# A change to a kernel

A Trainium2 kernel in raw Bass. Each change is traced through the code before it is run; then its result is given, and at the end why.

## The inputs

From the reference program:

~~~python
D_MODEL = 1024
BATCH = 1
SEQ = 512
DEPTH = 1
DEC_BATCH = 1
DEC_SEQ = 512
PAST_LEN = 128
GRID_W = 64
ROPE_THETA = 10000.0
Q_BLOCK = 128
RMS_EPS = 1e-6
GQA_HEADS = 8
GQA_KV_HEADS = 2
GQA_HEAD_DIM = 64
MLA_HEADS = 8
MLA_Q_LORA = 256
MLA_KV_LORA = 128
MLA_NOPE = 64
MLA_ROPE = 32
MLA_V = 64
D_GQA_OUT = GQA_HEADS * GQA_HEAD_DIM
D_MLA_OUT = MLA_HEADS * MLA_V
D_MIX = D_GQA_OUT + D_MLA_OUT
IN_SPLITS = (
    GQA_HEADS * GQA_HEAD_DIM,
    GQA_KV_HEADS * GQA_HEAD_DIM,
    GQA_KV_HEADS * GQA_HEAD_DIM,
    MLA_Q_LORA,
    MLA_KV_LORA,
    MLA_ROPE,
)
D_IN = sum(IN_SPLITS)
N_EXPERTS = 16
CAPACITY_FACTOR = 2
D_FF_EXPERT = 1024
kernel_name = "hybrid_gqa_mla_ec_moe_encoder"
_drawn_inputs = setup_inputs
def setup_inputs(seed: int = 0) -> dict:
    key = jax.random.key(seed)
    ks = jax.random.split(key, 24)
    f32 = jnp.float32
    def nrm(k, shape, fan_in):
        return jax.random.normal(k, shape, f32) * (fan_in ** -0.5)
    def gain(k, n):
        return 1.0 + 0.02 * jax.random.normal(k, (n,), f32)
    return {
        'x_prompt': jax.random.normal(ks[0], (BATCH, SEQ, D_MODEL), f32),
        'x_sample': jax.random.normal(ks[1], (DEC_BATCH, DEC_SEQ, D_MODEL), f32),
        'norm_attn': gain(ks[2], D_MODEL),
        'w_in': nrm(ks[3], (D_MODEL, D_IN), D_MODEL),
        'gqa_q_norm': gain(ks[4], GQA_HEAD_DIM),
        'gqa_k_norm': gain(ks[5], GQA_HEAD_DIM),
        'mla_q_a_norm': gain(ks[6], MLA_Q_LORA),
        'mla_w_uq': nrm(ks[7], (MLA_Q_LORA, MLA_HEADS * (MLA_NOPE + MLA_ROPE)), MLA_Q_LORA),
        'mla_q_nope_norm': gain(ks[8], MLA_NOPE),
        'mla_q_pe_norm': gain(ks[9], MLA_ROPE),
        'mla_kv_a_norm': gain(ks[10], MLA_KV_LORA),
        'mla_w_ukv': nrm(ks[11], (MLA_KV_LORA, MLA_HEADS * (MLA_NOPE + MLA_V)), MLA_KV_LORA),
        'mla_k_nope_norm': gain(ks[12], MLA_NOPE),
        'mla_k_pe_norm': gain(ks[13], MLA_ROPE),
        'out_norm_a': gain(ks[14], D_GQA_OUT),
        'out_norm_b': gain(ks[15], D_MLA_OUT),
        'w_o': nrm(ks[16], (D_MIX, D_MODEL), D_MIX),
        'norm_ffn': gain(ks[17], D_MODEL),
        'w_router': nrm(ks[18], (D_MODEL, N_EXPERTS), D_MODEL),
        'w_gate': nrm(ks[19], (N_EXPERTS, D_MODEL, D_FF_EXPERT), D_MODEL),
        'w_up': nrm(ks[20], (N_EXPERTS, D_MODEL, D_FF_EXPERT), D_MODEL),
        'w_down': nrm(ks[21], (N_EXPERTS, D_FF_EXPERT, D_MODEL), D_FF_EXPERT),
    }
def setup_inputs(seed=0):
    import zlib
    import numpy as np
    out = dict(_drawn_inputs(seed))
    spreads = {}
    factors = {'gqa_q_norm': 4.338,
     'gqa_k_norm': 3.893,
     'mla_q_a_norm': 3.763,
     'mla_q_nope_norm': 4.543,
     'mla_q_pe_norm': 6.606,
     'mla_k_nope_norm': 4.623,
     'mla_k_pe_norm': 7.026,
     'out_norm_a': 4.165,
     'out_norm_b': 4.308,
     'norm_ffn': 4.272}
    for name, (base, spread) in spreads.items():
        noise = np.random.default_rng([zlib.crc32(name.encode()), seed]).standard_normal(out[name].shape)
        drawn = base * np.exp(spread * noise) if base else spread * noise
        out[name] = __import__('jax').numpy.asarray(drawn.astype(out[name].dtype))
    for name, factor in factors.items():
        out[name] = (out[name] * factor).astype(out[name].dtype)
    return out
~~~

## The kernel

This version passes the check below. Parts that the changes do not touch are left out, as marked.

~~~python
from contextlib import ExitStack
import numpy as np
import concourse.bass as bass
from concourse import mybir
F32 = mybir.dt.float32
F32R = mybir.dt.float32r
U32 = mybir.dt.uint32
ALU = mybir.AluOpType
ACT = mybir.ActivationFunctionType
AX = mybir.AxisListType
P = 128
BANK = 512
EPS = 1e-6
SETS, SEQ, D = 2, 512, 1024
GRID_W, ROPE_THETA = 64, 10000.0
TS = SEQ // P
T = SETS * TS
KD = D // P
QH, KVH, HD = 8, 2, 64
MH, Q_LORA, KV_LORA, NOPE, PE_D, VD = 8, 256, 128, 64, 32, 64
QK = NOPE + PE_D
C_K = QH * HD
C_V = C_K + KVH * HD
C_CQ = C_V + KVH * HD
C_CKV = C_CQ + Q_LORA
C_KPE = C_CKV + KV_LORA
D_IN = C_KPE + PE_D
UQ = MH * QK
UKV = MH * (NOPE + VD)
KB = NOPE + PE_D + VD
HEADS = QH + MH
GROUP = QH // KVH
O_PARTS = [(0, QH), (QH, QH + MH // 2), (QH + MH // 2, HEADS)]
EXPERTS, FF = 16, 1024
# ... lines 35 to 40 left out
G_ATTN, G_QA, G_KVA, G_OUT, G_QN, G_KN, G_ROWS = 0, 8, 10, 11, 19, 20, 21
# ... lines 42 to 44 left out
def rotary_tables():
    out = []
    for rot in (HD, PE_D):
        half = rot // 2
        inv = (ROPE_THETA ** (-np.arange(0, half, 2, dtype=np.float32) / half)).astype(np.float32)
        row = np.repeat(np.arange(SEQ // GRID_W, dtype=np.float32), GRID_W)
# ... lines 51 to 71 left out
class Steps:
    def __init__(self, engine, sem):
        self.engine, self.sem, self.n = engine, sem, 0
    def did(self, instruction):
        instruction.then_inc(self.sem, 1)
        self.n += 1
    def wait(self):
        self.engine.wait_ge(self.sem, self.n)
def build(nc, a, out):
# ... lines 81 to 89 left out
    with ExitStack() as ctx:
        sb = lambda name, shape, dt=F32: ctx.enter_context(nc.sbuf_tensor(name, shape, dt))
        ps = ctx.enter_context(nc.psum_tensor("ps", [P, 8, BANK], F32))
# ... lines 93 to 97 left out
        k["gq"] = sb("gq", [P, TS, 2, HD])
        k["gk"] = sb("gk", [P, TS, 2, HD])
        k["gqp"] = sb("gqp", [P, TS, 2, PE_D])
        k["gkp"] = sb("gkp", [P, TS, 2, PE_D])
        k["gcol"] = sb("gcol", [P, G_ROWS])
# ... lines 103 to 117 left out
        rows = Map(arena)
        pj = rows("pj", [P, TS, D_IN])
        q_rows = rows("q_rows", [P, TS, MH, QK])
        kv_rows = rows("kv_rows", [P, TS, MH, KB])
# ... lines 122 to 185 left out
        wo = {}
# ... lines 187 to 229 left out
        o_stored = ctx.enter_context(nc.semaphore("o_stored"))
        wo_loaded = ctx.enter_context(nc.semaphore("wo_loaded"))
# ... lines 232 to 235 left out
def project(phase, a, x_dram, k, tp, w, att, pj, q_rows, kv_rows, w_raw, uq_raw, ukv_raw, ps, banks, pj_dram, q_dram, kv_dram):
    x, xhi, xlo, chi, clo, sq, ra, small = (tp[n] for n in ("x", "xhi", "xlo", "chi", "clo", "sq", "ra", "small"))
    sqk, sqq = tp["sqk"], tp["sqq"]
    heads = QH + KVH
    LAST = T - 1
# ... lines 241 to 243 left out
    ssk, rsk = small[:, 48:48 + MH], small[:, 56:56 + MH]
    ssb, rsb = small[:, 64:64 + 2 * MH], small[:, 80:80 + 2 * MH]
# ... lines 246 to 250 left out
    rows_ready, mla_ready = sem("rows_ready"), sem("mla_ready")
# ... lines 252 to 255 left out
    whi_done, wlo_done = sem("whi_done"), sem("wlo_done")
    ssx_done, rx_done = sem("ssx_done"), sem("rx_done")
    xt_ready, xhi_done, xlo_done = sem("xt_ready"), sem("xhi_done"), sem("xlo_done")
    lat_done, lat_squared, proj_done, row_copied, row_squared = (
        sem(n) for n in ("lat_done", "lat_squared", "proj_done", "row_copied", "row_squared"))
# ... lines 261 to 263 left out
    ukv_done, kv_done = sem("ukv_done"), sem("kv_done")
    stat_l, stat_a, stat_k, stat_b = sem("stat_l"), sem("stat_a"), sem("stat_k"), sem("stat_b")
    rl_done, ra_done, rk_done, rb_done = sem("rl_done"), sem("ra_done"), sem("rk_done"), sem("rb_done")
# ... lines 267 to 269 left out
    def sync_program(sp):
# ... lines 271 to 273 left out
        for row, name, n in ((G_ATTN, "norm_attn", D), (G_QA, "mla_q_a_norm", Q_LORA),
                             (G_KVA, "mla_kv_a_norm", KV_LORA), (G_OUT, "out_norm_a", C_K),
                             (G_OUT + C_K // P, "out_norm_b", MH * VD)):
            sp.dma_start(tp["grow"][row:row + n // P, :], a[name].rearrange("(r c) -> r c", c=P)).then_inc(gains_loaded, 16)
        for row, name in ((G_QN, "mla_q_nope_norm"), (G_KN, "mla_k_nope_norm")):
            sp.dma_start(tp["grow"][row:row + 1, 0:NOPE], a[name].rearrange("(r c) -> r c", r=1)).then_inc(gains_loaded, 16)
# ... lines 280 to 286 left out
        for t in range(2, T):
# ... lines 288 to 291 left out
            if u >= 0:
                sp.wait_ge(rows_ready, u + 1)
                sp.dma_start(pj_dram[:, u, :], pj[:, u, 0:C_CQ]).then_inc(pj_stored[u], 16)
                sp.wait_ge(mla_ready, u + 1)
                sp.dma_start(q_dram[:, u, :], q_rows[:, u].rearrange("p h c -> p (h c)")).then_inc(mla_stored[u], 16)
                sp.dma_start(kv_dram[:, u, :], kv_rows[:, u].rearrange("p h c -> p (h c)")).then_inc(mla_stored[u], 16)
# ... lines 298 to 304 left out
        sp.wait_ge(proj_done, T)
        sp.dma_start(qB[:].rearrange("p t h c -> p t (h c)"), q_dram).then_inc(mla_back, 16)
        sp.dma_start(kvB[:].rearrange("p t h c -> p t (h c)"), kv_dram).then_inc(mla_back, 16)
    def gpsimd_program(pool):
        steps = Steps(pool, psteps)
# ... lines 310 to 312 left out
        steps.wait()
# ... lines 314 to 322 left out
        def inverse_root(dst, src, scale, done):
            steps.did(pool.tensor_scalar(src, src, scale, EPS, ALU.mult, ALU.add))
            steps.wait()
            pool.tensor_tensor(dst, src, k["minus_half"][:, 0:src.shape[1]], ALU.pow).then_inc(done, 1)
        def mean(src, at):
            steps.did(pool.tensor_tensor(src, src, k["invn"][:, at:at + src.shape[1]], ALU.mult))
            steps.wait()
# ... lines 330 to 339 left out
        def query_roots(u):
            pool.wait_ge(stat_b, u + 1)
            mean(ssb, STATS)
            inverse_root(rsb, ssb, 1.0, rb_done)
        def key_roots(u):
            pool.wait_ge(stat_k, u + 1)
            inverse_root(rsk, ssk, 1.0 / NOPE, rk_done)
        x_root(0)
        x_root(1)
# ... lines 349 to 356 stand in the diff
            if t >= 1:
                key_roots(t - 1)
                if t + 1 < T:
                    x_root(t + 1)
        row_roots(LAST)
        return query_roots, key_roots
    def tensor_program(pe):
# ... lines 364 to 366 left out
        def x_transposes(t):
            pe.wait_ge(x_loaded[t % 2], 16 * (t // 2 + 1))
            if t:
                pe.wait_ge(xlo_done, 2 * t)
# ... lines 371 to 384 left out
        def queries(u):
            pe.wait_ge(clo_done, u + 1)
            if u:
                pe.wait_ge(kv_done, 3 * u)
            for n in range(2):
                dst = u_ps[:, n * BANK:n * BANK + half]
                for i in range(2):
                    for lhs, rhs in ((chi, "uqhi"), (chi, "uqlo"), (clo, "uqhi")):
                        last = pe.matmul(dst, lhs[:, i, :], w[rhs][:, i, n * half:(n + 1) * half],
                                         start=(i == 0 and rhs == "uqhi" and lhs is chi), stop=(i == 1 and lhs is clo))
            last.then_inc(uq_done, 1)
        def keys_values(u):
# ... lines 397 to 410 left out
        def project_latents(t):
            pe.wait_ge(xlo_done, 2 * t + 2)
# ... lines 413 to 418 left out
            for c in range(KD):
                chunk(t, c, groups[1])
        def project_keys_values(t):
# ... lines 422 to 427 stand in the diff
                x_transposes(1)
            if c % 4 == 0:
                pe.wait_ge(xlo_done, c // 4 + 1)
            pe.wait_ge(wlo_done, c + 1)
            latent = chunk(0, c, groups[0])
            if c == KD - 1:
                latent.then_inc(lat_done, 1)
# ... lines 435 to 446 stand in the diff
            else:
                keys_values(t - 1)
                if t + 1 < T:
# ... lines 450 to 458 stand in the diff
            for i in range(KD):
                act.wait_ge(w_loaded[i], 16)
# ... lines 461 to 466 stand in the diff
                               scale=k["gcol"][:, G_QA + i:G_QA + i + 1]).then_inc(whi_done, 1)
            act.activation(w["ukvhi"][:], ukv_raw[:], ACT.Copy, scale=k["gcol"][:, G_KVA:G_KVA + 1]).then_inc(whi_done, 1)
        def x_high(t):
            act.wait_ge(x_loaded[t % 2], 16 * (t // 2 + 1))
            for b in range(2):
                act.wait_ge(xt_ready, 2 * t + b + 1)
                if t >= 2 and b == 0:
                    act.wait_ge(proj_done, t - 1)
                act.activation(xhi[t % 2][:, 4 * b:4 * b + 4, :], xt_ps[b].rearrange("p (a c) -> p a c", a=4),
                               ACT.Copy).then_inc(xhi_done, 1)
# ... lines 477 to 482 left out
        def latent_rows(t):
            act.wait_ge(lat_done, t + 1)
            act.wait_ge(rx_done, t + 1)
# ... lines 486 to 492 stand in the diff
            act.wait_ge(lat_copied, t + 1)
            act.activation(sq[:, C_CQ:D_IN], pj[:, t % TS, C_CQ:D_IN], ACT.Square).then_inc(lat_squared, 1)
        def latents_high(u):
# ... lines 496 to 498 left out
            act.activation(chi[:], c_ps.rearrange("p (a c) -> p a c", a=3), ACT.Copy).then_inc(chi_done, 1)
        def queries(u):
            act.wait_ge(uq_done, u + 1)
            if u >= TS:
                act.wait_ge(mla_stored[u - TS], 32)
            act.activation(q_rows[:, u % TS].rearrange("p (n h) c -> p n (h c)", n=2),
                           ps[:, 6:8, 0:half], ACT.Copy).then_inc(q_copied, 1)
            if u:
                act.wait_ge(stat_b, u)
            act.activation(sqq[:].rearrange("p (n c) -> p n c", n=2), ps[:, 6:8, 0:half], ACT.Square).then_inc(q_copied, 1)
        def rows(t):
            act.wait_ge(proj_done, t + 1)
            act.wait_ge(ssx_done, min(t + 2, T))
            act.wait_ge(stat_a, t)
            act.activation(pj[:, t % TS, 0:C_CQ], row_ps, ACT.Copy, scale=rx[:, t:t + 1]).then_inc(row_copied, 1)
            act.wait_ge(row_copied, t + 1)
            act.activation(sq[:, 0:C_V], pj[:, t % TS, 0:C_V], ACT.Square).then_inc(row_squared, 1)
        def keys_values(u):
            act.wait_ge(ukv_done, u + 1)
            nope = u_ps.rearrange("p (h c) -> p h c", h=MH)[:, :, 0:NOPE]
            value = u_ps.rearrange("p (h c) -> p h c", h=MH)[:, :, NOPE:NOPE + VD]
            if u:
                act.wait_ge(stat_k, u)
            act.activation(sqk[:].rearrange("p (h c) -> p h c", h=MH), nope, ACT.Square).then_inc(kv_done, 1)
            act.activation(kv_rows[:, u % TS, :, 0:NOPE], nope, ACT.Copy).then_inc(kv_done, 1)
            act.activation(kv_rows[:, u % TS, :, QK:KB], value, ACT.Copy).then_inc(kv_done, 1)
# ... lines 525 to 530 stand in the diff
            latent_rows(t)
            if t == 1:
                latents_high(0)
                x_high(2)
                queries(0)
                keys_values(0)
            else:
                keys_values(t - 1)
# ... lines 539 to 547 stand in the diff
            return col.unsqueeze(2).to_broadcast([P, n, m])
        def rotate(rows_ap, heads, rot, tab_ap, tmp):
            v = rows_ap.rearrange("p h (a b q) -> p h a b q", a=2, b=2)
            tv = tmp.rearrange("p (h a b q) -> p h a b q", h=heads, a=2, b=2)
            sin = tab_ap[:, 1, :].rearrange("p (a b q) -> p a b q", a=2, b=2)
            for b in range(2):
                for i in range(2):
                    steps.did(dve.tensor_tensor(tv[:, :, i, b, :], v[:, :, i, 1 - b, :],
                                                sin[:, i, b, :].unsqueeze(1).to_broadcast([P, heads, rot // 4]), ALU.mult))
            steps.wait()
            steps.did(dve.tensor_tensor(rows_ap, rows_ap, tab_ap[:, 0, :].unsqueeze(1).to_broadcast([P, heads, rot]), ALU.mult))
            steps.wait()
            return dve.tensor_tensor(rows_ap, rows_ap, tmp.rearrange("p (h c) -> p h c", h=heads), ALU.add)
        def split_weights():
            for i in range(KD):
                gain = k["gcol"][:, G_ATTN + i:G_ATTN + i + 1]
                dve.wait_ge(whi_done, 2 * i + 1)
                dve.scalar_tensor_tensor(out=w["latlo"][:, i, :], in0=w_raw[:, i, C_CQ:D_IN], scalar=gain,
                                         in1=w["lathi"][:, i, :].bitcast(F32), op0=ALU.mult, op1=ALU.subtract)
# ... lines 567 to 572 stand in the diff
                                         in1=w["uqhi"][:, i, :].bitcast(F32), op0=ALU.mult, op1=ALU.subtract).then_inc(wlo_done, 1)
            dve.wait_ge(whi_done, 2 * KD + 3)
            dve.scalar_tensor_tensor(out=w["ukvlo"][:], in0=ukv_raw[:], scalar=k["gcol"][:, G_KVA:G_KVA + 1],
                                     in1=w["ukvhi"][:].bitcast(F32), op0=ALU.mult, op1=ALU.subtract).then_inc(wlo_done, 1)
        def tables():
            dve.wait_ge(tables_loaded, 5 * 16)
            at = 0
            for name, rot, c0 in (("gq", HD, 0), ("gk", HD, 0), ("gqp", PE_D, 2 * HD), ("gkp", PE_D, 2 * HD)):
# ... lines 581 to 591 left out
            steps.wait()
        dve.wait_ge(gt_ready, 1)
        dve.tensor_copy(k["gcol"][:], ps[:, 5, 0:G_ROWS]).then_inc(gcol_ready, 1)
        dve.wait_ge(gcol_ready, 1)
        dve.tensor_scalar(k["gcol"][:, G_QN:G_QN + 1], k["gcol"][:, G_QN:G_QN + 1], float(QK) ** -0.5, None,
                          ALU.mult).then_inc(gcol_ready, 1)
        def x_low(t):
            for b in range(2):
                dve.wait_ge(xhi_done, 2 * t + b + 1)
                cols = slice(4 * b, 4 * b + 4)
                dve.tensor_tensor(xlo[t % 2][:, cols, :], xt_ps[b].rearrange("p (a c) -> p a c", a=4),
                                  xhi[t % 2][:, cols, :].bitcast(F32), ALU.subtract).then_inc(xlo_done, 1)
# ... lines 604 to 607 left out
        def latent_stats(t):
            dve.wait_ge(lat_squared, t + 1)
            steps.did(dve.tensor_reduce(ssl[:, 0:1], sq[:, C_CQ:C_CKV], AX.X, ALU.add))
            steps.did(dve.tensor_reduce(ssl[:, 1:2], sq[:, C_CKV:C_KPE], AX.X, ALU.add))
            dve.tensor_reduce(ssl[:, 2:3], sq[:, C_KPE:D_IN], AX.X, ALU.add).then_inc(stat_l, 1)
        def latent_norms(t):
            row = pj[:, t % TS, :]
            dve.wait_ge(rl_done, t + 1)
            steps.did(dve.tensor_scalar(row[:, C_CKV:C_KPE], row[:, C_CKV:C_KPE], rsl[:, 1:2], None, ALU.mult))
            dve.tensor_scalar(row[:, C_CQ:C_CKV], row[:, C_CQ:C_CKV], rsl[:, 0:1], None, ALU.mult).then_inc(c_normed, 1)
            steps.did(dve.tensor_scalar(row[:, C_KPE:D_IN], row[:, C_KPE:D_IN], rsl[:, 2:3], None, ALU.mult))
        def row_stats(t):
            dve.wait_ge(row_squared, t + 1)
            dve.tensor_reduce(ssa, sq[:, 0:C_V].rearrange("p (h c) -> p h c", h=heads), AX.X, ALU.add).then_inc(stat_a, 1)
        def row_norms(t):
            qk = pj[:, t % TS, 0:C_V].rearrange("p (h c) -> p h c", h=heads)
# ... lines 624 to 640 stand in the diff
            steps.did(dve.tensor_reduce(ssb[:, 0:MH], squares[:, :, 0:NOPE], AX.X, ALU.add))
            dve.tensor_reduce(ssb[:, MH:2 * MH], squares[:, :, NOPE:QK], AX.X, ALU.add).then_inc(stat_b, 1)
# ... lines 643 to 665 stand in the diff
        tables()
# ... lines 667 to 680 stand in the diff
                latent_norms(t)
# ... lines 682 to 690 stand in the diff
def attend(phase, project_signals, a, k, att, wo, ps, banks, o_rows, o_stored, wo_loaded):
    rows_ready, mla_ready, kv_done, proj_done, row_copied, pj_back, mla_back, xlo_done, clo_done = (
        project_signals[n] for n in ("rows_ready", "mla_ready", "kv_done", "proj_done", "row_copied", "pj_back", "mla_back",
                                     "xlo_done", "clo_done"))
    STEPS = 8
# ... lines 696 to 702 stand in the diff
    for g in range(ALL):
        h = g % HEADS
        if h >= QH or h % GROUP == 0:
            preps.append(("k", g))
        key_of[g] = sum(1 for kind, _ in preps if kind == "k") - 1
        preps.append(("q", g))
    prep_index = {p: n for n, p in enumerate(preps)}
    due = {}
    for kind, g in preps:
# ... lines 712 to 721 left out
    wo_hi, wo_scaled, wo_lo = sem("wo_hi"), sem("wo_scaled"), sem("wo_lo")
    def rows_of(g):
        return att["rows"][g // HEADS]
    def value_of(g):
        pj, _, kv_rows = rows_of(g)
# ... lines 727 to 731 left out
    def wait_for_rows(engine, g):
# ... lines 733 to 736 left out
        elif g == HEADS:
            engine.wait_ge(rows_ready, T)
        elif g == HEADS + QH:
            engine.wait_ge(mla_ready, T)
    def pair_cols(u):
        return slice(u % 2 * P, (u % 2 + 1) * P)
    def sync_program(sp):
        for s in range(SETS):
            for h0, h1 in O_PARTS:
                cols = slice(h0 * VD, h1 * VD)
                sp.wait_ge(o_done, HEADS * s + h1)
                sp.dma_start(o_rows[TS * s:TS * (s + 1), :, cols].rearrange("t p d -> p t d"),
                             att["rows"][s][0][:, :, cols]).then_inc(o_stored, 16)
            if s == 0:
                sp.wait_ge(o_stored, 16 * len(O_PARTS))
                for i in range(KD // 2):
                    if i >= 2:
                        sp.wait_ge(wo_lo, 2 * (i - 1))
                    sp.dma_start(wo["raw"][:, 2 * (i % 2):2 * (i % 2) + 2, :],
                                 a["w_o"].rearrange("(k p) n -> p k n", p=P)[:, 2 * i:2 * i + 2, :]).then_inc(wo_loaded, 16)
# ... lines 757 to 765 stand in the diff
        keys = [g for kind, g in preps if kind == "k"]
        pool.wait_ge(proj_done, T)
        for n, g in enumerate(keys):
            wait_for_rows(pool, g)
            if n >= 2:
                pool.wait_ge(pv_done, TS // 2 * keys[n - 1])
            v = att["v"][n % 2]
            pool.tensor_copy(v[:, :, 0, :], value_of(g)).then_inc(vhi_done, 1)
            pool.wait_ge(vhi_done, n + 1)
            pool.tensor_tensor(v[:, :, 1, :], value_of(g), v[:, :, 0, :].bitcast(F32), ALU.subtract).then_inc(vlo_done, 1)
            if n == 0:
                query_roots(T - 1)
# ... lines 778 to 784 stand in the diff
            h = g % HEADS
            if kind == "k":
                wait_for_rows(pe, g)
            if n:
                pe.wait_ge(prep_lo, n)
            for i in range(TS):
                if h < QH:
                    c = h * HD if kind == "q" else C_K + h // GROUP * HD
                    src, dst = pj[:, i, c:c + HD], ps[0:HD, PREP, i * P:(i + 1) * P]
                else:
                    src = q_rows[:, i, h - QH, :] if kind == "q" else kv_rows[:, i, h - QH, 0:QK]
                    dst = ps[0:QK, PREP, i * P:(i + 1) * P]
                last = pe.transpose(dst, src, k["ident"][:])
            last.then_inc(prep_ready, 1)
# ... lines 799 to 823 left out
        def values(m):
            g, qi = units[2 * m]
            pe.wait_ge(ptlo_done, 2 * m + 2)
            if qi == 0:
                pe.wait_ge(vlo_done, key_of[g] + 1)
                if g == 0:
                    pe.wait_ge(kv_done, 3 * T)
# ... lines 831 to 841 left out
        def transpose_output(g):
            pe.wait_ge(ot_added, g + 1)
            if g:
                pe.wait_ge(o_done, g)
# ... lines 846 to 853 stand in the diff
            for kind, g in due.get(u, []):
                prepare(kind, g)
            if u < NU:
                scores(u)
            if 0 <= u - 3 < NU:
                transpose_probs(u - 3)
            if u >= 10 and (u - 10) % TS == 0:
# ... lines 861 to 867 stand in the diff
            act.wait_ge(prep_ready, n + 1)
            if kind == "q":
                dst = qhi[g % 2]
                if g >= 2:
                    act.wait_ge(score_ready, TS * (g - 1))
            else:
                dst = khi[key_of[g] % 2]
                if key_of[g] >= 2:
                    act.wait_ge(score_ready, TS * (g - 1))
            src = ps[:, PREP, :]
            if h < QH and kind == "q":
                act.activation(dst[0:HD, :], src[0:HD, :], ACT.Copy, scale=float(HD) ** -0.5).then_inc(prep_hi, 1)
            elif h < QH:
                act.activation(dst[0:HD, :], src[0:HD, :], ACT.Copy)
                act.activation(dst[HD:P, :], src[0:HD, :], ACT.Copy).then_inc(prep_hi, 1)
# ... lines 883 to 890 stand in the diff
                act.wait_ge(pv_done, TS // 2 * (g + 1))
                if g:
                    act.wait_ge(ot_added, g)
                act.activation(otv[:], ps[VD:P, OT_BANK, :], ACT.Copy).then_inc(ot_copied, 1)
            for kind, g in due.get(u, []):
                prepare(kind, g)
# ... lines 897 to 903 left out
            if u == 2:
                keys_values(T - 1)
            if 0 <= u - 3 < NU:
                v = u - 3
                act.wait_ge(pt_ready, v + 1)
                if v >= 4:
# ... lines 910 to 921 stand in the diff
            dve.wait_ge(prep_hi, n + 1)
            src = ps[:, PREP, :]
            if h < QH and kind == "q":
                dst = qhi[g % 2]
                dve.scalar_tensor_tensor(out=dst[HD:P, :], in0=src[0:HD, :], scalar=float(HD) ** -0.5,
                                         in1=dst[0:HD, :].bitcast(F32), op0=ALU.mult, op1=ALU.subtract).then_inc(prep_lo, 1)
            elif h < QH:
                kk = key_of[g] % 2
                for part in (slice(0, HD), slice(HD, P)):
                    last = dve.tensor_tensor(klo[kk][part, :], src[0:HD, :], khi[kk][part, :].bitcast(F32), ALU.subtract)
                last.then_inc(prep_lo, 1)
            else:
                hi, lo = (qhi[g % 2], qlo[g % 2]) if kind == "q" else (khi[key_of[g] % 2], klo[key_of[g] % 2])
# ... lines 935 to 942 stand in the diff
                dve.wait_ge(ot_copied, g + 1)
                if g:
                    dve.wait_ge(o_ready, g)
                dve.tensor_tensor(ot[:], ps[0:VD, OT_BANK, :], otv[:], ALU.add).then_inc(ot_added, 1)
# ... lines 947 to 958 left out
            if u >= 10 and (u - 10) % TS == 0:
                g = (u - 10) // TS
                h = g % HEADS
                pj, rsum = rows_of(g)[0], att["rsum"][:, g % 2, :]
                dve.wait_ge(exp_done, TS * (g + 1))
                dve.reciprocal(rsum, att["sum"][:, TS * g:TS * (g + 1)]).then_inc(rsum_done, 1)
                dve.wait_ge(o_ready, g + 1)
                dve.wait_ge(rsum_done, g + 1)
# ... lines 967 to 982 stand in the diff
    with Phase(nc, "p") as phase:
        project_programs, signals = project(phase, a, x_dram, k, temps, w, att, pj, q_rows, kv_rows, w_raw, uq_raw, ukv_raw,
                                            ps, banks, pj_dram, q_dram, kv_dram)
        attend_programs = attend(phase, signals, a, k, att, wo, ps, banks, o_rows, o_stored, wo_loaded)
        with nc.Block() as block:
            @block.sync
            def _(sp):
                project_programs[0](sp)
                attend_programs[0](sp)
            @block.gpsimd
            def _(pool):
# ... lines 994 to 1003 stand in the diff
def load_chunk(sp, a, moe, raw_loaded, slot, name, e, i):
    src = a[name][bass.ds(e, 1), 2 * i * P:2 * (i + 1) * P, :].rearrange("e (k p) n -> p (e k) n", p=P)
    dst = moe["raw"][slot][:].rearrange("p (k n) -> p k n", k=2)
    sp.dma_start(dst, src).then_inc(raw_loaded[slot], 16)
def route(nc, a, x_dram, k, wo, moe, ps, banks, o_rows, out_rows, h2_rows, raw_loaded, o_stored):
    o, xr, h2, gffn, sq, wr, small = (wo[n] for n in ("o", "x", "h2", "gffn", "sq", "wr", "small"))
    othi, otlo, x1, h2T = (wo[n] for n in ("othi", "otlo", "x1", "h2T"))
# ... lines 1011 to 1016 left out
    with Phase(nc, "m") as phase:
# ... lines 1018 to 1026 left out
        with nc.Block() as block:
# ... lines 1028 to 1044 left out
            def _(pool):
                steps = Steps(pool, psteps)
                def inverse_root(dst, src, n, done):
                    steps.did(pool.tensor_scalar(src, src, 1.0 / n, EPS, ALU.mult, ALU.add))
                    steps.wait()
# ... lines 1050 to 1122 left out
            def _(act):
# ... lines 1124 to 1133 left out
                for t in range(T + 2):
                    if t + 1 < T:
                        squares(t + 1)
                    if t >= 2:
                        u = t - 2
                        for b in range(2):
# ... lines 1140 to 1142 left out
                            act.activation(h2T[:, 4 * b:4 * b + 4, :], ps[:, HT[b], :].rearrange("p (a c) -> p a c", a=4),
                                           ACT.Copy).then_inc(ht_copied, 1)
                    if t < T:
                        for b in range(2):
# ... lines 1147 to 1149 left out
                            act.activation(othi[t % 2][:, 4 * b:4 * b + 4, :], ps[:, OT[b], :].rearrange("p (a c) -> p a c", a=4),
                                           ACT.Copy).then_inc(othi_done, 1)
# ... lines 1152 to 1163 left out
            def _(dve):
                steps = Steps(dve, vsteps)
                def group_rows(t):
                    dve.wait_ge(ro_done, t + 1)
                    for n in range(2):
                        cols = slice(n * C_K, (n + 1) * C_K)
                        dve.tensor_scalar(o[t % 3][:, cols], o[t % 3][:, cols], ro(t)[:, n:n + 1], None, ALU.mult).then_inc(on_done, 1)
                group_rows(0)
                for t in range(T + 3):
# ... lines 1173 to 1189 left out
                    if 1 <= t <= T:
# ... lines 1191 to 1196 left out
                        dve.scalar_tensor_tensor(out=h2[u % 2][:], in0=x1[u % 2][:], scalar=r2(u), in1=gffn[:],
                                                 op0=ALU.mult, op1=ALU.mult).then_inc(h2_done, 1)
                    if 2 <= t <= T + 1:
# ... lines 1200 to 1205 left out
                        dve.tensor_scalar(aff, aff, lrec(u), None, ALU.mult).then_inc(aff_done, 1)
# ... lines 1207 to 1214 left out
def top_eight(dve, k, s, r, steps):
# ... lines 1216 to 1218 left out
    steps.wait()
    steps.did(dve.max_index(k["idx8"][:, cols], k["gates"][:, cols], aff))
    steps.wait()
    steps.did(dve.match_replace(aff, k["gates"][:, cols], aff, -1.0))
    steps.wait()
def experts(nc, a, k, moe, ps, banks, out, h2_dram, raw_loaded):
    raw, hi, lo = moe["raw"], moe["hi"], moe["lo"]
    xe, xehi, xelo, silu, h, hthi, htlo, y = (moe[n] for n in ("xe", "xehi", "xelo", "silu", "h", "hthi", "htlo", "y"))
    X, G, U, Y = (0, 1), (2, 3), (4, 5), (6, 7)
    LAST = EXPERTS - 1
# ... lines 1229 to 1241 left out
    with Phase(nc, "m") as phase:
# ... lines 1243 to 1251 left out
        with nc.Block() as block:
# ... lines 1253 to 1270 left out
            def _(pool):
# ... lines 1272 to 1288 left out
                for j in range(POOL_LO):
                    pool.wait_ge(hi_done, j + 1)
                    pool.tensor_tensor(lo[j][:], raw[j][:], hi[j][:].bitcast(F32), ALU.subtract).then_inc(lo_done, 1)
# ... lines 1292 to 1305 left out
                for n in range(2):
                    pool.wait_ge(y_done, 2 * LAST + n + 1)
# ... lines 1308 to 1311 left out
            def _(pe):
# ... lines 1313 to 1343 left out
                def last_down():
                    for n in range(2):
                        for d in range(DOWN_CHUNKS):
                            w = slot_of(EXPERTS, d)
                            if n == 0:
                                pe.wait_ge(lo_done, TAIL + d + 1)
                                if d % 2 == 0:
                                    pe.wait_ge(htlo_done, 2 * LAST + d // 2 + 1)
# ... lines 1352 to 1358 left out
                def turn(e, more):
# ... lines 1360 to 1373 left out
                    else:
                        pe.wait_ge(h_done, 2 * LAST + 1)
# ... lines 1376 to 1378 left out
                    if not more:
                        pe.wait_ge(h_done, 2 * LAST + 2)
# ... lines 1381 to 1398 left out
            def _(act):
                def split(e, j):
# ... lines 1401 to 1404 left out
                    act.activation(hi[s][:], raw[s][:], ACT.Copy).then_inc(hi_done, 1)
                def high(dst, b, ready, n, done):
                    act.wait_ge(ready, n)
                    act.activation(dst[:, 4 * b:4 * b + 4, :], ps[:, X[b], :].rearrange("p (a c) -> p a c", a=4), ACT.Copy).then_inc(done, 1)
# ... lines 1409 to 1412 left out
                def turn(e, more):
# ... lines 1414 to 1431 left out
                    for n in range(2):
                        act.activation(y[:, n * BANK:(n + 1) * BANK], ps[:, Y[n], :], ACT.Copy,
                                       scale=moe["gT"][:, bass.ds(e - 1, 1)]).then_inc(y_done, 1)
# ... lines 1435 to 1452 left out
                act.wait_ge(added, 16 * LAST)
                for n in range(2):
                    act.wait_ge(y_half, n + 1)
                    act.activation(y[:, n * BANK:(n + 1) * BANK], ps[:, G[n], :], ACT.Copy,
                                   scale=moe["gT"][:, LAST:LAST + 1]).then_inc(y_done, 1)
            @block.vector
            def _(dve):
                steps = Steps(dve, vsteps)
                def split(e, j):
                    s = slot_of(e, j)
                    dve.wait_ge(hi_done, at(e, j) + 1)
                    dve.tensor_tensor(lo[s][:], raw[s][:], hi[s][:].bitcast(F32), ALU.subtract).then_inc(lo_done, 1)
                def low(dst, part, b, ready, n, done):
                    dve.wait_ge(ready, n)
                    cols = slice(4 * b, 4 * b + 4)
                    dve.tensor_tensor(dst[:, cols, :], ps[:, X[b], :].rearrange("p (a c) -> p a c", a=4),
                                      part[:, cols, :].bitcast(F32), ALU.subtract).then_inc(done, 1)
                def product(e):
                    for n in range(2):
                        cols = slice(n * BANK, (n + 1) * BANK)
                        dve.wait_ge(silu_done, 2 * e + n + 1)
                        dve.tensor_tensor(h[:, cols], ps[:, U[n], :], silu[:, cols], ALU.mult).then_inc(h_done, 1)
# ... lines 1475 to 1540 left out
~~~

## The check

Each version is built for the chip and then run in the instruction-level simulator with its race detector on. The run must end, and the outputs must be finite and agree with the reference within bounds. A version can fail by a data race, a semaphore race, a deadlock, NaN or inf, wrong values, a read of memory that it has not written, or a refusal by the build. The simulator fills memory that was never written with NaN and refuses most reads of bytes that still belong to an earlier tile.

## Change 1, to the kernel above

~~~diff
--- before.py
+++ after.py
@@ -349,8 +349,8 @@
         for t in range(T):
             if t >= 1:
                 row_roots(t - 1)
-                if t >= 2:
-                    query_roots(t - 1)
+            if t >= 2:
+                query_roots(t - 1)
             latent_roots(t)
             if t == 1:
                 query_roots(0)
@@ -422,6 +422,13 @@
             for c in range(KD):
                 last = chunk(t, c, groups[2])
             last.then_inc(proj_done, 1)
+        def first_key():
+            pe.wait_ge(xlo_done, 2 * T)
+        def finish_tile(between):
+            project_keys_values(LAST)
+            between()
+            queries(LAST)
+            return keys_values
         x_transposes(0)
         for c in range(KD):
             if c == 2:
@@ -435,12 +442,12 @@
             chunk(0, c, groups[1])
             last = chunk(0, c, groups[2])
         last.then_inc(proj_done, 1)
-        pe.wait_ge(wlo_done, KD + 3)
         for t in range(1, T):
             project_latents(t)
             if t == 1:
                 latent_transposes(0)
                 x_transposes(2)
+                pe.wait_ge(wlo_done, KD + 3)
                 queries(0)
                 project_queries(1)
                 keys_values(0)
@@ -450,9 +457,10 @@
                     x_transposes(t + 1)
                 project_queries(t)
             latent_transposes(t)
+            if t == LAST:
+                return first_key, finish_tile
             project_keys_values(t)
             queries(t)
-        return keys_values
     def scalar_program(act):
         def split_weights():
             act.wait_ge(gcol_ready, 2)
@@ -461,6 +469,7 @@
                 gain = k["gcol"][:, G_ATTN + i:G_ATTN + i + 1]
                 act.activation(w["lathi"][:, i, :], w_raw[:, i, C_CQ:D_IN], ACT.Copy, scale=gain).then_inc(whi_done, 1)
                 act.activation(w["rowhi"][:, i, :], w_raw[:, i, 0:C_CQ], ACT.Copy, scale=gain).then_inc(whi_done, 1)
+        def split_up_weights():
             act.wait_ge(u_loaded, 32)
             for i in range(2):
                 act.activation(w["uqhi"][:, i, :], uq_raw[:, i, :], ACT.Copy,
@@ -486,7 +495,7 @@
             act.wait_ge(ssx_done, max(2, t + 1))
             act.wait_ge(stat_l, t)
             if t == 0:
-                act.wait_ge(wlo_done, KD + 3)
+                act.wait_ge(wlo_done, KD)
             if t >= TS:
                 act.wait_ge(pj_stored[t - TS], 16)
             act.activation(pj[:, t % TS, C_CQ:D_IN], lat_ps, ACT.Copy, scale=rx[:, t:t + 1]).then_inc(lat_copied, 1)
@@ -525,6 +534,7 @@
         x_high(0)
         split_weights()
         x_high(1)
+        split_up_weights()
         latent_rows(0)
         rows(0)
         for t in range(1, T):
@@ -539,9 +549,10 @@
                 if t + 1 < T:
                     x_high(t + 1)
             latents_high(t)
+            if t == LAST:
+                return rows, queries, keys_values
             rows(t)
             queries(t)
-        return keys_values
     def vector_program(dve):
         steps = Steps(dve, vsteps)
         def broadcast(col, n, m):
@@ -567,6 +578,7 @@
                 dve.wait_ge(whi_done, 2 * i + 2)
                 dve.scalar_tensor_tensor(out=w["rowlo"][:, i, :], in0=w_raw[:, i, 0:C_CQ], scalar=gain,
                                          in1=w["rowhi"][:, i, :].bitcast(F32), op0=ALU.mult, op1=ALU.subtract).then_inc(wlo_done, 1)
+        def split_up_weights():
             for i in range(2):
                 dve.wait_ge(whi_done, 2 * KD + 1 + i)
                 dve.scalar_tensor_tensor(out=w["uqlo"][:, i, :], in0=uq_raw[:, i, :], scalar=k["gcol"][:, G_QA + i:G_QA + i + 1],
@@ -624,17 +636,22 @@
             dve.wait_ge(ra_done, t + 1)
             steps.did(dve.tensor_tensor(qk, qk, broadcast(rsa, heads, HD), ALU.mult))
             steps.wait()
-        def rotations(t):
-            i = t % TS
-            row = pj[:, i, :]
-            qk = row[:, 0:C_V].rearrange("p (h c) -> p h c", h=heads)
-            kpe = row[:, C_KPE:D_IN].rearrange("p (h c) -> p h c", h=1)
-            steps.did(rotate(kpe, 1, PE_D, k["gkp"][:, i], ra[:, 0:PE_D]))
+        def rotate_keys_pe(t):
+            kpe = pj[:, t % TS, C_KPE:D_IN].rearrange("p (h c) -> p h c", h=1)
+            steps.did(rotate(kpe, 1, PE_D, k["gkp"][:, t % TS], ra[:, 0:PE_D]))
             steps.wait()
-            steps.did(rotate(qk[:, 0:QH], QH, HD, k["gq"][:, i], ra[:, 0:C_K]))
-            rotate(qk[:, QH:], KVH, HD, k["gk"][:, i], ra[:, C_K:C_V]).then_inc(rows_ready, 1)
+        def rotate_queries(t):
+            q = pj[:, t % TS, 0:C_K].rearrange("p (h c) -> p h c", h=QH)
+            steps.did(rotate(q, QH, HD, k["gq"][:, t % TS], ra[:, 0:C_K]))
+        def rotate_keys(t):
+            keys = pj[:, t % TS, C_K:C_V].rearrange("p (h c) -> p h c", h=KVH)
+            rotate(keys, KVH, HD, k["gk"][:, t % TS], ra[:, C_K:C_V]).then_inc(rows_ready, 1)
             steps.wait()
             dve.wait_ge(rows_ready, t + 1)
+        def rotations(t):
+            rotate_keys_pe(t)
+            rotate_queries(t)
+            rotate_keys(t)
         def query_stats(u):
             dve.wait_ge(q_copied, 2 * (u + 1))
             squares = sqq[:].rearrange("p (h c) -> p h c", h=MH)
@@ -643,23 +660,32 @@
         def key_stats(u):
             dve.wait_ge(kv_done, 3 * u + 1)
             dve.tensor_reduce(ssk, sqk[:].rearrange("p (h c) -> p h c", h=MH), AX.X, ALU.add).then_inc(stat_k, 1)
-        def mla_norms(u):
+        def mla_parts(u):
             i = u % TS
             kn, q = kv_rows[:, i, :, 0:NOPE], q_rows[:, i]
-            dve.wait_ge(kv_done, 3 * u + 3)
-            steps.did(dve.tensor_copy(kv_rows[:, i, :, NOPE:QK],
-                                      pj[:, i, C_KPE:D_IN].unsqueeze(1).to_broadcast([P, MH, PE_D])))
-            dve.wait_ge(rk_done, u + 1)
-            steps.did(dve.tensor_tensor(kn, kn, broadcast(rsk, MH, NOPE), ALU.mult))
-            dve.wait_ge(rb_done, u + 1)
-            steps.did(dve.tensor_tensor(q[:, :, 0:NOPE], q[:, :, 0:NOPE], broadcast(rsb[:, 0:MH], MH, NOPE), ALU.mult))
-            steps.did(dve.tensor_tensor(q[:, :, NOPE:QK], q[:, :, NOPE:QK], broadcast(rsb[:, MH:2 * MH], MH, PE_D), ALU.mult))
-            steps.wait()
-            rotate(q[:, :, NOPE:QK], MH, PE_D, k["gqp"][:, i], ra[:, 0:MH * PE_D]).then_inc(mla_ready, 1)
-            dve.wait_ge(mla_ready, u + 1)
+            def shared_keys():
+                dve.wait_ge(kv_done, 3 * u + 3)
+                steps.did(dve.tensor_copy(kv_rows[:, i, :, NOPE:QK],
+                                          pj[:, i, C_KPE:D_IN].unsqueeze(1).to_broadcast([P, MH, PE_D])))
+            def keys():
+                dve.wait_ge(rk_done, u + 1)
+                steps.did(dve.tensor_tensor(kn, kn, broadcast(rsk, MH, NOPE), ALU.mult))
+            def queries():
+                dve.wait_ge(rb_done, u + 1)
+                steps.did(dve.tensor_tensor(q[:, :, 0:NOPE], q[:, :, 0:NOPE], broadcast(rsb[:, 0:MH], MH, NOPE), ALU.mult))
+            def queries_pe():
+                steps.did(dve.tensor_tensor(q[:, :, NOPE:QK], q[:, :, NOPE:QK], broadcast(rsb[:, MH:2 * MH], MH, PE_D), ALU.mult))
+                steps.wait()
+                rotate(q[:, :, NOPE:QK], MH, PE_D, k["gqp"][:, i], ra[:, 0:MH * PE_D]).then_inc(mla_ready, 1)
+                dve.wait_ge(mla_ready, u + 1)
+            return shared_keys, keys, queries, queries_pe
+        def mla_norms(u):
+            for part in mla_parts(u):
+                part()
         x_low(0)
         split_weights()
         x_low(1)
+        split_up_weights()
         latent_stats(0)
         row_stats(0)
         latent_norms(0)
@@ -667,14 +693,17 @@
         for t in range(1, T):
             if t >= 2:
                 query_stats(t - 1)
-            row_norms(t - 1)
-            rotations(t - 1)
-            latent_stats(t)
+                row_norms(t - 1)
+                rotations(t - 1)
             if t == 1:
                 latents_low(0)
                 x_low(2)
+            latent_stats(t)
+            if t == 1:
+                latent_norms(1)
+                row_norms(0)
+                rotations(0)
                 query_stats(0)
-                latent_norms(1)
                 key_stats(0)
             else:
                 key_stats(t - 1)
@@ -682,9 +711,10 @@
                 if t + 1 < T:
                     x_low(t + 1)
             latents_low(t)
+            if t == LAST:
+                return row_stats, query_stats, key_stats, row_norms, rotate_keys_pe, rotate_queries, rotate_keys, mla_parts
             mla_norms(t - 1)
             row_stats(t)
-        return query_stats, key_stats, row_norms, rotations, mla_norms
     signals = {"rows_ready": rows_ready, "mla_ready": mla_ready, "kv_done": kv_done, "proj_done": proj_done,
                "row_copied": row_copied, "pj_back": pj_back, "mla_back": mla_back, "xlo_done": xlo_done, "clo_done": clo_done}
     return (sync_program, gpsimd_program, tensor_program, scalar_program, vector_program), signals
@@ -696,7 +726,6 @@
     ALL = SETS * HEADS
     units = [(g, i) for g in range(ALL) for i in range(TS)]
     NU = len(units)
-    SECOND = HEADS * TS
     qhi, khi = att["hi"]
     qlo, klo = att["lo"]
     preps, key_of = [], {}
@@ -757,9 +786,11 @@
     def gpsimd_program(pool, query_roots, key_roots):
         def split_output_weights(pool, i):
             gain, raw = k["gcol"][:, G_OUT + i:G_OUT + i + 1], wo["raw"][:, i % 4, :]
-            pool.wait_ge(wo_hi, i + 1)
+            pool.wait_ge(wo_loaded, 16 * (KD // 2) if i >= KD - 4 else 16 * 2)
             pool.tensor_scalar(raw, raw, gain, None, ALU.mult).then_inc(wo_scaled, 1)
             pool.wait_ge(wo_scaled, i + 1)
+            pool.tensor_copy(wo["hi"][:, i, :], raw).then_inc(wo_hi, 1)
+            pool.wait_ge(wo_hi, i + 1)
             pool.tensor_tensor(wo["lo"][:, i, :], raw, wo["hi"][:, i, :].bitcast(F32), ALU.subtract).then_inc(wo_lo, 1)
         split_after = {HEADS + GROUP: (0, 1), HEADS + QH: (2, 3), HEADS + QH + 1: (4,), HEADS + QH + 2: (5,),
                        HEADS + QH + 3: (6,), HEADS + QH + 4: (7,)}
@@ -778,7 +809,7 @@
                 key_roots(T - 1)
             for i in split_after.get(g, ()):
                 split_output_weights(pool, i)
-    def tensor_program(pe, keys_values):
+    def tensor_program(pe, first_key, finish_tile):
         def prepare(kind, g):
             n = prep_index[kind, g]
             pj, q_rows, kv_rows = rows_of(g)
@@ -846,8 +877,9 @@
             for i in range(TS):
                 last = pe.transpose(ps[:, O_BANK, i * VD:(i + 1) * VD], ot[:, i * P:(i + 1) * P], k["ident"][0:VD, 0:VD])
             last.then_inc(o_ready, 1)
-        for kind, g in due.get(-1, []):
-            prepare(kind, g)
+        first_key()
+        prepare("k", 0)
+        keys_values = finish_tile(lambda: prepare("q", 0))
         for u in range(NU + STEPS):
             if u == 2:
                 keys_values(T - 1)
@@ -861,7 +893,7 @@
                 transpose_output((u - 10) // TS)
             if u >= 6 and u % 2 == 0 and (u - 6) // 2 < PAIRS:
                 values((u - 6) // 2)
-    def scalar_program(act, keys_values):
+    def scalar_program(act, rows, queries, keys_values):
         def prepare(kind, g):
             n = prep_index[kind, g]
             h = g % HEADS
@@ -883,8 +915,11 @@
             else:
                 gain = G_QN if kind == "q" else G_KN
                 act.activation(dst[0:QK, :], src[0:QK, :], ACT.Copy, scale=k["gcol"][0:QK, gain:gain + 1]).then_inc(prep_hi, 1)
-        for kind, g in due.get(-1, []):
-            prepare(kind, g)
+        act.wait_ge(proj_done, T - 1)
+        prepare("k", 0)
+        rows(T - 1)
+        prepare("q", 0)
+        queries(T - 1)
         for u in range(NU + STEPS):
             if u >= 9 and (u - 9) % TS == 0:
                 g = (u - 9) // TS
@@ -910,12 +945,7 @@
                     act.wait_ge(pv_done, v // 2 - 1)
                 act.activation(pthi[v // 2 % 2][:, :, pair_cols(v)],
                                ps[:, T_BANKS[v % 2], :].rearrange("p (a c) -> p a c", a=TS), ACT.Copy).then_inc(pthi_done, 1)
-            if u >= SECOND and u % 4 == 2 and 4 <= (u - SECOND) // 4 < KD + 4:
-                i = (u - SECOND) // 4 - 4
-                act.wait_ge(wo_loaded, 16 * (KD // 2) if i >= KD - 4 else 16 * 2)
-                act.activation(wo["hi"][:, i, :], wo["raw"][:, i % 4, :], ACT.Copy,
-                               scale=k["gcol"][:, G_OUT + i:G_OUT + i + 1]).then_inc(wo_hi, 1)
-    def vector_program(dve, query_stats, key_stats, row_norms, rotations, mla_norms):
+    def vector_program(dve, row_stats, query_stats, key_stats, row_norms, rotate_keys_pe, rotate_queries, rotate_keys, mla_parts):
         def prepare(kind, g):
             n = prep_index[kind, g]
             h = g % HEADS
@@ -935,8 +965,14 @@
                 gain = G_QN if kind == "q" else G_KN
                 dve.scalar_tensor_tensor(out=lo[0:QK, :], in0=src[0:QK, :], scalar=k["gcol"][0:QK, gain:gain + 1],
                                          in1=hi[0:QK, :].bitcast(F32), op0=ALU.mult, op1=ALU.subtract).then_inc(prep_lo, 1)
-        for kind, g in due.get(-1, []):
-            prepare(kind, g)
+        LAST = T - 1
+        before, last = mla_parts(LAST - 1), mla_parts(LAST)
+        slots = {2: lambda: query_stats(LAST), 4: before[0], 5: before[1], 7: before[2], 9: before[3],
+                 12: lambda: key_stats(LAST), 15: lambda: row_norms(LAST), 19: lambda: rotate_keys_pe(LAST),
+                 23: lambda: rotate_queries(LAST), 27: lambda: rotate_keys(LAST), 31: last[0], 33: last[1], 37: last[2], 41: last[3]}
+        prepare("k", 0)
+        row_stats(LAST)
+        prepare("q", 0)
         for u in range(NU + STEPS):
             if u >= 9 and (u - 9) % TS == 0:
                 g = (u - 9) // TS
@@ -967,16 +1003,8 @@
                 dve.tensor_tensor(pj[:, :, h * VD:(h + 1) * VD],
                                   ps[:, O_BANK, 0:TS * VD].rearrange("p (i c) -> p i c", i=TS),
                                   rsum.unsqueeze(2).to_broadcast([P, TS, VD]), ALU.mult).then_inc(o_done, 1)
-            if u == 2:
-                query_stats(T - 1)
-            elif u == 5:
-                key_stats(T - 1)
-            elif u == 12:
-                row_norms(T - 1)
-            elif u == 15:
-                rotations(T - 1)
-            elif u == 20:
-                mla_norms(T - 1)
+            if u in slots:
+                slots[u]()
     return sync_program, gpsimd_program, tensor_program, scalar_program, vector_program
 def project_and_attend(nc, a, x_dram, k, temps, w, att, wo, pj, q_rows, kv_rows, w_raw, uq_raw, ukv_raw,
                        ps, banks, o_rows, o_stored, wo_loaded, pj_dram, q_dram, kv_dram):
@@ -994,10 +1022,10 @@
                 attend_programs[1](pool, *project_programs[1](pool))
             @block.tensor
             def _(pe):
-                attend_programs[2](pe, project_programs[2](pe))
+                attend_programs[2](pe, *project_programs[2](pe))
             @block.scalar
             def _(act):
-                attend_programs[3](act, project_programs[3](act))
+                attend_programs[3](act, *project_programs[3](act))
             @block.vector
             def _(dve):
                 attend_programs[4](dve, *project_programs[4](dve))
~~~

### Trace

1. Hunks in order.
- Pool loop: `if t >= 2: query_roots(t - 1)` is dedented.
- PE: adds `first_key` and `finish_tile`. `wlo_done` KD+3 = 11 moves past `x_transposes(2)`. PE returns at t=7 before the last key/value projection.
- ACT: `split_up_weights` is split out and put after `x_high(1)`. `latent_rows(0)` waits `wlo_done` 8. Returns before `rows(7)`.
- DVE: same split. `rotations` and `mla_norms` are cut into parts. The t=1 order changes. Returns before `mla_norms(6)` and `row_stats(7)`.
- Attend pool: the `wo["hi"]` copy moves from ACT to Pool.
- Attend PE/ACT/DVE: `prepare("k", 0)`, `prepare("q", 0)` interleave with the last tile (bank PREP, `prep_ready`, `prep_hi`, `prep_lo`).
- DVE: a `slots` table at u = 2, 4, 5, 7, 9, 12, 15, 19, 23, 27, 31, 33, 37, 41, touching `ssb`, `rsb`, `ssk`, `rsk`, `ra`, rows.
- Block: tuples are unpacked.

2. Pool loop. The dedented call ran only when t >= 2 before, and t >= 2 implies t >= 1. The order at t=2 is still `row_roots(1)`, `query_roots(1)`, `latent_roots(2)`. Nothing changes.

3. Weight splits. `wlo_done` gets 8 from `rowlo`, 2 from `uqlo`, 1 from `ukvlo`: 11. PE's first use of `uqhi`/`uqlo` is `queries(0)`, directly after the moved wait, so operands are complete. `latent_rows(0)` writes `pj[:, 0]` after only 8; whether `uq_raw` shares bytes with `pj` is in left-out lines. Sizes: `pj` 4*1184*4 = 18944 bytes, and if `w_raw` is laid as [P, 8, 1184] it takes 37888, so up-weights placed behind it would miss `pj`. `q_rows` and `kv_rows` writes follow PE's wait for 11. No fault is shown.

4. Does x_high(1) before the up-weights stall? It needs `xt_ready` 4, produced by `x_transposes(1)` at c=2, which needs `wlo_done` 2 at most from DVE. DVE's `split_weights` needs `whi_done` up to 16 from ACT's first function, already issued. It closes.

5. DVE at t=1: `latents_low(0)`, `x_low(2)`, `latent_stats(1)`, `latent_norms(1)`, `row_norms(0)`, `rotations(0)`. `x_low(2)` waits `xhi_done` 6; ACT gets there through `latent_rows(1)` (`stat_l` 1, `lat_done` 2) and `latents_high(0)`. PE's `x_transposes(2)` needs `xlo_done` 4, from `x_low(1)`. The visible part holds no cycle; the tail of `x_high` is left out. `latent_norms(1)` needs `rl_done` 2; Pool reaches it after `row_roots(0)` with `stat_a` 1, already given. It closes on `rl_done`.

6. Last tile, PE: `first_key` waits `xlo_done` 16, transposes k 0, then `project_keys_values(7)` raises `proj_done` to 8, then q 0 (needs `prep_lo` 1), then `queries(7)`. ACT: `proj_done` 7, prepare k, `rows(7)` with `proj_done` 8 and `stat_a` 7, prepare q, `queries(7)` with `stat_b` 7. DVE: prepare k, `row_stats(7)`, prepare q. Each wait named here has an earlier producer in the visible lines: `stat_a` 7 from `row_stats(6)` at t=6, `stat_b` 7 from `query_stats(6)` at t=7. The bank number of PREP and the aliases of `khi` are left out.

7. Output weights: Pool now waits `wo_loaded`, scales `raw`, waits `wo_scaled` i+1, copies to `wo["hi"]`, waits `wo_hi` i+1, subtracts. All operands are SBUF as used before, and the same-engine dependences have waits, which the Trainium skill's GPSIMD page asks for across Q7 cores. i=0..3 use `wo_loaded` 32, i=4..7 use 64. The chunk reload waits `wo_lo` 2 or 4, issued by Pool before the wait for 64. Order is closed.

8. Slots: `before = mla_parts(6)`, `last = mla_parts(7)`. The sequence is u=2 `query_stats(7)`, u=4 `shared_keys(6)`, u=5 `keys(6)`, u=7 `queries(6)`, u=9 `queries_pe(6)`, u=12 `key_stats(7)`. Statistics buffers are single: `ssb, rsb = small[:, 64:64 + 2 * MH], small[:, 80:80 + 2 * MH]`, with no tile index. Formerly `mla_norms(6)` ran in the projection loop at t=7, before `query_stats(7)` at u=2. Does anything keep tile 6's `rsb` alive now?

9. Middle trip t=3 for comparison: `query_stats(2)`, later `mla_norms(2)` reads `rsb`, and only at t=4 does `query_stats(3)` raise `stat_b` to 4. Pool's overwrite of `rsb` therefore follows the read. That protection rests purely on DVE order, with `stat_b` incremented after the reads.

10. At the end: DVE u=2 runs `query_stats(7)`, which waits `q_copied` 16 and raises `stat_b` to 8. Pool at n == 0, after the two `v` operations, runs `query_roots(T - 1)`: `pool.wait_ge(stat_b, u + 1)` = 8, then `mean(ssb, STATS)`, then `inverse_root(rsb, ssb, 1.0, rb_done)`. Its last instruction writes `rsb` and raises `rb_done` to 8. Between `stat_b` 8 and that write Pool waits only on its own steps.

11. DVE at u=7 runs `dve.wait_ge(rb_done, u + 1)` with u=6, so 7. That was met by `query_roots(6)` in the projection loop. It reads `broadcast(rsb[:, 0:MH], ...)`, and u=9 reads `rsb[:, MH:2 * MH]`, both after the signal that lets Pool write. No wait on `rb_done` 8 precedes these reads, and no Pool wait covers `mla_ready` 7. The write of `rsb` by Pool and the two reads by DVE are unordered. If Pool goes first, tile 6's queries also get tile 7's roots.

12. Could another wait order them? Pool's earlier `wait_ge(proj_done, T)` and `vhi_done` 1 come before `stat_b` 8 and do not involve DVE's u=7. DVE's waits at u=4 and u=5 are `kv_done` 21 and `rk_done` 7, older events. The score work between u=2 and u=9 depends on PE and ACT. Pool's `vlo_done` 1 is raised before `query_roots(7)`, so even a chain through values does not include the `rsb` write. Nothing orders the pair.

13. The key side: `key_stats(7)` is at u=12, after `keys(6)` at u=5, so Pool's `rsk` write follows the read of tile 6. Later, `last[1]` waits `rk_done` 8 and `last[2]` waits `rb_done` 8. `rotate_keys_pe(7)` at 19 precedes `last[0]` at 31. The last slot, 41, precedes head 16's units from 64. These close.

14. Weighing: no visible deadlock stops the run before the slots. The missing order on `rsb` is present on every schedule, and wrong values would only be its consequence. The forecast is a data race between Pool's tile-7 `rsb` write and DVE's tile-6 reads at u=7 and u=9.

Verdict before the run: it fails with a data race (chance of passing: 5 in 100).

### Result

The version failed with a data race.

~~~text
RaceCondition: Single-core race (core 0)
READ(small_61) without proper synchronization with prior op WRITE(small_61) which is Pool instruction #111, but this READ is only synchronized with Pool instructions through #108.
Prior Instruction I-459 :  PL TensorTensor wait:S[pool_steps_p]>=57 out=[dt.float32@small_61_set+80:[[128, 128], [1, 16]]] in=[dt.float32@small_61_set+64:[[128, 128], [1, 16]], dt.float32@minus_half_set:[[16, 128], [1, 16]]] op=AluOpType.pow  update:S[rb_done_p]++1
Current Instruction I-5734 : DVE TensorTensor wait:S[rb_done_p]>=7 out=[dt.float32@q_rows_51_set+1536:[[3072, 128], [96, 8], [1, 64]]] in=[dt.float32@q_rows_51_set+1536:[[3072, 128], [96, 8], [1, 64]], dt.float32@small_61_set+80:[[128, 128], [1, 8], [0, 64]]] op=AluOpType.mult  update:S[vector_steps_p]++1
~~~

## Trying a fix

Step 11 found it: Pool #111 writes `rsb` at `small_61` offset 80, while DVE I-5734 reads it after only `rb_done_p` 7. Both tile-6 query parts must precede `query_stats(LAST)`. Moving them earlier keeps the `sqq` read at u=2 and also protects `ssb` from an early overwrite.

~~~diff
--- before.py
+++ after.py
@@ -968,5 +968,5 @@
         LAST = T - 1
         before, last = mla_parts(LAST - 1), mla_parts(LAST)
-        slots = {2: lambda: query_stats(LAST), 4: before[0], 5: before[1], 7: before[2], 9: before[3],
+        slots = {0: before[2], 1: before[3], 2: lambda: query_stats(LAST), 4: before[0], 5: before[1],
                  12: lambda: key_stats(LAST), 15: lambda: row_norms(LAST), 19: lambda: rotate_keys_pe(LAST),
                  23: lambda: rotate_queries(LAST), 27: lambda: rotate_keys(LAST), 31: last[0], 33: last[1], 37: last[2], 41: last[3]}
~~~

DVE now waits `rb_done` 7 and finishes both reads of `rsb` before raising `stat_b` to 8, so Pool's tile-7 write is ordered behind them. Pool raises 7 inside its projection loop, so no cycle forms. `mla_ready` 7 now precedes tile 6's key parts, but attention waits for 8. The remaining risk is a hidden fault in left-out aliases, later slots or the output-weight work moved to Pool. Chance of passing: 80 in 100.

The patched version passed the check.

The run confirms the reordering; the patched version was not run on a chip. The patch cures the fault, and gives up only the later slots 7 and 9 of tile 6's query parts. "must precede `query_stats(LAST)`" is too strong: a Pool wait for `mla_ready` 7 before `query_roots(T - 1)` is another place, not run. No message showed a fault on `ssb`; `latent_norms(7)` already waits `rl_done` 8, which Pool raises after `query_roots(6)`.

## Why change 1 failed

The deciding rule, from the code and the message, is that a reused buffer needs an order from its last read to its next write. In the starting kernel `mla_norms(6)` ran before `query_stats(7)`, so DVE order and the wait on `mla_ready` 7 protected `rsb`. The Trainium skill's architecture page calls unsynchronised access between engines a real hazard. A chip could scale tile 6's queries with tile 7's roots.

The trace in hindsight. The forecast was right. Steps 8 to 12 decided it: they found the single `rsb`, the early `stat_b` 8, the wait for only `rb_done` 7, and no other order. One word is too strong: step 9 says that the protection rests purely on DVE order, but `mla_norms` also waits on its steps and on `mla_ready` before the next `query_stats`. The message confirms the pair for the read at u = 7; the `rsb` read at u = 9 was also unordered, but the message does not name it. Step 3 leaned on a guessed layout of `uq_raw`, step 5 on the unprinted tail of `x_high`, and step 6 on unprinted banks and aliases. The patched version keeps all of those lines and passes, so the simulator raises none of these doubts.

To carry over. When a reader of a single-buffered statistic is moved past the step that publishes the next tile's statistic, check that the other engine's overwrite still waits for that reader. A count for the old tile (`rb_done` 7) proves arrival, not that the buffer stays intact.
